# A change to a kernel

A Trainium2 kernel in Tile for eight cores. Each change is traced through the code before it is run; then its result is given, and at the end why.

## The inputs

From the reference program:

~~~python
D_MODEL = 2048
BATCH = 1
SEQ = 256
DEPTH = 1
GRID_W = 64
CTX_LEN = 256
DA_HEADS = 8
DA_HEAD_DIM = 64
DA_V = 2 * DA_HEAD_DIM
MLA_HEADS = 8
MLA_Q_RANK = 512
MLA_KV_RANK = 256
MLA_NOPE = 128
MLA_ROPE = 64
MLA_V = 128
MLA_SCALE = (MLA_NOPE + MLA_ROPE) ** -0.5
ROPE_DIM = 64
ROPE_THETA = 10000.0
FFN_HIDDEN = -(-8 * D_MODEL // (3 * 256)) * 256
Q_BLOCK = 128
EPS = 1e-6
DA_Q_W = DA_HEADS * 2 * DA_HEAD_DIM
DA_K_W = DA_HEADS * 2 * DA_HEAD_DIM
DA_V_W = DA_HEADS * DA_V
_IN_SIZES = (DA_Q_W, DA_K_W, DA_V_W, MLA_Q_RANK, MLA_KV_RANK, MLA_ROPE, D_MODEL, D_MODEL)
_IN_SPLITS = tuple(sum(_IN_SIZES[:i + 1]) for i in range(len(_IN_SIZES) - 1))
IN_W = sum(_IN_SIZES)
kernel_name = "hybrid_diffattn_mla_gated_dit_block"
_drawn_inputs = setup_float32
def setup_float32(seed: int = 0) -> dict:
    key = jax.random.key(0)
    ks = jax.random.split(key, 22)
    f32 = jnp.float32
    def w(k, shape, fan_in):
        return jax.random.normal(k, shape, f32) * fan_in ** -0.5
    def gain(k, shape):
        return 1.0 + 0.02 * jax.random.normal(k, shape, f32)
    return {
        "x": jax.random.normal(ks[0], (BATCH, SEQ, D_MODEL), f32),
        "c": jax.random.normal(ks[1], (BATCH, D_MODEL), f32),
        "ctx": jax.random.normal(ks[2], (BATCH, CTX_LEN, D_MODEL), f32),
        "c_ctx": jax.random.normal(ks[3], (D_MODEL,), f32),
        "w_ada": w(ks[4], (DEPTH, D_MODEL, 6 * D_MODEL), D_MODEL),
        "b_ada": 0.01 * jax.random.normal(ks[5], (DEPTH, 6 * D_MODEL), f32),
        "norm1_g": gain(ks[6], (DEPTH, D_MODEL)),
        "norm2_g": gain(ks[7], (DEPTH, D_MODEL)),
        "w_in": w(ks[8], (DEPTH, D_MODEL, IN_W), D_MODEL),
        "da_lambda": 0.1 * jax.random.normal(ks[9], (DEPTH, 4, DA_HEAD_DIM), f32),
        "da_subln_g": gain(ks[10], (DEPTH, DA_V)),
        "mla_q_norm_g": gain(ks[11], (DEPTH, MLA_Q_RANK)),
        "mla_kv_norm_g": gain(ks[12], (DEPTH, MLA_KV_RANK)),
        "w_uq": w(ks[13], (DEPTH, MLA_Q_RANK, MLA_HEADS * (MLA_NOPE + MLA_ROPE)), MLA_Q_RANK),
        "w_ukv": w(ks[14], (DEPTH, MLA_KV_RANK, MLA_HEADS * (MLA_NOPE + MLA_V)), MLA_KV_RANK),
        "w_o_da": w(ks[15], (DEPTH, DA_HEADS * DA_V, D_MODEL), DA_HEADS * DA_V),
        "w_o_mla": w(ks[16], (DEPTH, MLA_HEADS * MLA_V, D_MODEL), MLA_HEADS * MLA_V),
        "w_out": w(ks[17], (DEPTH, D_MODEL, D_MODEL), D_MODEL),
        "w_ffn_gate": w(ks[18], (DEPTH, D_MODEL, FFN_HIDDEN), D_MODEL),
        "w_ffn_up": w(ks[19], (DEPTH, D_MODEL, FFN_HIDDEN), D_MODEL),
        "w_ffn_down": w(ks[20], (DEPTH, FFN_HIDDEN, D_MODEL), FFN_HIDDEN),
        "final_norm_g": gain(ks[21], (D_MODEL,)),
    }
def setup_float32(seed=0):
    import zlib
    import numpy as np
    out = dict(_drawn_inputs(seed))
    spreads = {}
    factors = {'b_ada': 3.789,
     'norm1_g': 8.0,
     'norm2_g': 3.873,
     'da_lambda': 8.0,
     'da_subln_g': 24.118,
     'mla_q_norm_g': 8.0,
     'mla_kv_norm_g': 8.0,
     'final_norm_g': 7.496}
    for name, (base, spread) in spreads.items():
        noise = np.random.default_rng([zlib.crc32(name.encode()), seed]).standard_normal(out[name].shape)
        drawn = base * np.exp(spread * noise) if base else spread * noise
        out[name] = __import__('jax').numpy.asarray(drawn.astype(out[name].dtype))
    for name, factor in factors.items():
        out[name] = (out[name] * factor).astype(out[name].dtype)
    return out
def setup_inputs():
    return {k: jnp.asarray(v).astype(jnp.bfloat16) for k, v in setup_float32(0).items()}
~~~

## The kernel

This version passes the check below.

~~~python
import contextlib
import numpy as np
import concourse.bass as bass
from concourse import mybir
BF = mybir.dt.bfloat16
F16 = mybir.dt.float16
F32 = mybir.dt.float32
AF = mybir.ActivationFunctionType
ALU = mybir.AluOpType
AX = mybir.AxisListType
EPS = 1e-6
MLA_SCALE = (128 + 64) ** -0.5
DA_SCALE = 64 ** -0.5
CORES = ("core_a", "core_b", "hbm")
GROUPS = [list(range(8))]
def input_shard_spec():
    return {
        "x": (None, None, CORES),
        "ctx": (None, None, CORES),
        "w_uq": (None, None, CORES),
        "w_ukv": (None, None, CORES),
        "w_o_da": (None, None, CORES),
        "w_o_mla": (None, None, CORES),
        "w_out": (None, None, CORES),
        "w_ffn_gate": (None, None, CORES),
        "w_ffn_up": (None, None, CORES),
        "w_ffn_down": (None, CORES, None),
        "norm1_g": (None, CORES),
        "norm2_g": (None, CORES),
        "final_norm_g": (CORES,),
    }
def _tables():
    t = np.arange(256)
    inv = 10000.0 ** (-np.arange(16, dtype=np.float32) / 16)
    row = (t // 64).astype(np.float32)
    col = (t % 64).astype(np.float32)
    cos = np.zeros((64, 256), np.float32)
    sin = np.zeros((64, 256), np.float32)
    for d in range(64):
        pos = row if d < 32 else col
        cos[d] = np.cos(pos * inv[d % 16])
        sin[d] = np.sin(pos * inv[d % 16])
    return cos, sin
def kernel(tc, ins, outs):
    nc = tc.nc
    out = outs[0]
    V, S, G, T = nc.vector, nc.scalar, nc.gpsimd, nc.tensor
    SP = nc.sync
    cos_np, sin_np = _tables()
    d_id = nc.inline_tensor(np.eye(128, dtype=np.float16), name="c_id")
    d_cst = nc.inline_tensor(np.concatenate([cos_np, sin_np], axis=1).astype(np.float16), name="c_cst")
    SYNC = mybir.DependencyInfo(mybir.DependencyClass.Sync, mybir.DependencyReason.DATA)
    chain = []
    def gated(inst, gate):
        if gate is not None:
            tc.add_manual_dep(inst.ins, gate.ins.name, SYNC, reason="an exchange goes first")
        return inst
    def bulk(inst, gate=None):
        gated(inst, gate)
        if len(chain) >= 3:
            tc.add_manual_dep(inst.ins, chain[-3].ins.name, SYNC, reason="keep the DMA queues short for the exchanges")
        chain.append(inst)
        return inst
    with contextlib.ExitStack() as es:
        P = es.enter_context(tc.sbuf_pool(name="P", bufs=1))
        W2 = es.enter_context(tc.sbuf_pool(name="W2", bufs=2))
        PS = es.enter_context(tc.psum_pool(name="PS", bufs=8))
        Ep = es.enter_context(tc.sbuf_pool(name="E", bufs=1))
        ET = mybir.EngineType
        es.enter_context(tc.manual_schedule(engines={ET.SP, ET.PE, ET.Activation, ET.DVE, ET.Pool}))
        def ps(shape, dt=F32):
            return PS.tile(shape, dt, tag="ps", name="ps")
        class Exchange:
            def __init__(self, dsts):
                self.dsts, self.i, self.incs = dsts, 0, []
                self.cc = es.enter_context(contextlib.ExitStack())
                self.h = self.cc.enter_context(tc.collective(replica_groups=GROUPS, shared_outs=dsts, sems=len(dsts)))
            def send(self, src, **pat):
                n_ = len(self.incs)
                pat = pat or dict(repeat="R p f -> S p R f")
                self.incs.append(self.h.remote_dma_broadcast_einops(self.dsts[n_], src, remote_sem=self.h.sems[n_], **pat))
            def wait(self, n=None):
                end = len(self.incs) if n is None else self.i + n
                while self.i < end:
                    self.h.wait_inc(self.h.sems[self.i], self.incs[self.i], acquire=[self.dsts[self.i]])
                    self.i += 1
            def close(self):
                self.wait()
                self.cc.close()
        pid_sp = SP.partition_id()
        xo = P.tile([128, 4, 256], BF, name="xo")
        for i, n_ in ((2, "x"), (0, "ctx")):
            S.dma_start(out=xo[:, i:i + 2, :], in_=ins[n_][0].rearrange("(t p) c -> p t c", p=128))
        id16 = P.tile([128, 128], F16, name="id16")
        S.dma_start(out=id16[:], in_=d_id[:, :])
        stgc = P.tile([32, 128], BF, name="stgc")
        G.dma_start(out=stgc[0:16, :], in_=ins["c"][0, :].rearrange("(k p) -> k p", p=128))
        G.dma_start(out=stgc[16:32, :], in_=ins["c_ctx"][:].rearrange("(k p) -> k p", p=128))
        stgb = P.tile([14, 128], BF, name="stgb")
        S.dma_start(out=stgb[12:14, :], in_=ins["norm1_g"][0, :].rearrange("(b p) -> b p", p=128))
        ssa = P.tile([128, 8, 4], F32, name="ssa")
        hT = Ep.tile([128, 2, 2, 8, 256], F16, name="hT", offset=86528)
        lata = Ep.tile([128, 2, 8, 256], F16, name="lata", offset=102912)
        omla = P.tile([128, 8, 256], BF, name="omla")
        odaa = P.tile([128, 8, 256], BF, name="odaa")
        ma = Ep.tile([128, 2, 8, 256], BF, name="ma", offset=57344)
        ua = P.tile([128, 2, 8, 257], BF, name="ua")
        sta2 = P.tile([128, 8, 2], F32, name="sta2")
        xa = Exchange([ssa[:]] + [hT[:, i // 2, i % 2] for i in range(4)] + [lata[:, 1], lata[:, 0], omla[:], odaa[:], ma[:, 0], ma[:, 1], ua[:, 0], ua[:, 1], sta2[:]])
        stg = P.tile([9, 128], BF, name="stg")
        lam1 = P.tile([1, 4, 64], BF, name="lam1")
        mhalf = P.tile([128, 4], F32, name="mhalf")
        V.memset(mhalf[:], -0.5)
        onesb = P.tile([128, 1], BF, name="onesb")
        V.memset(onesb[:], 1.0)
        ones16 = P.tile([128, 128], BF, name="ones16")
        V.memset(ones16[:], 1.0)
        wd5 = Ep.tile([128, 2048], BF, name="wd5", offset=65536)
        V.memset(wd5[64:128, :], 0.0)
        hh = P.tile([128, 6, 256], BF, name="hh")
        V.memset(hh[64:128, 5, :], 0.0)
        for dst, src in (
            (lam1[:], ins["da_lambda"][0:1, :, :]),
            (stg[0:2, :], ins["norm2_g"][0, :].rearrange("(b p) -> b p", p=128)),
            (stg[2:3, :], ins["da_subln_g"][0:1, :]),
            (stg[3:7, :], ins["mla_q_norm_g"][0, :].rearrange("(s p) -> s p", p=128)),
            (stg[7:9, :], ins["mla_kv_norm_g"][0, :].rearrange("(s p) -> s p", p=128)),
        ):
            G.dma_start(out=dst, in_=src)
        w_ada, w_in = ins["w_ada"], ins["w_in"]
        def ada_load(j, off, gates=(None, None)):
            t = Ep.tile([128, 16, 256], BF, name=f"ada{j}", offset=off)
            for h in range(2):
                bulk(SP.dma_start(
                    out=t[:, 8 * h:8 * h + 8, :],
                    in_=w_ada[0, 1024 * h:1024 * h + 1024, bass.ds(pid_sp * 256 + j * 2048, 256)].rearrange("(k p) c -> p k c", p=128),
                ), gates[h])
            return t
        def win_load(name, c0, stride, n, off, gate=None, halves=None):
            t = Ep.tile([128, 16, n], BF, name=name, offset=off)
            halves = halves or (2 if n > 128 else 1)
            for h in range(halves):
                r = 2048 // halves
                bulk(SP.dma_start(
                    out=t[:, 16 // halves * h:16 // halves * (h + 1), :],
                    in_=w_in[0, r * h:r * (h + 1), bass.ds(pid_sp * stride + c0, n)].rearrange("(k p) c -> p k c", p=128),
                ), gate if h == 0 else None)
            return t
        ada = {}
        ada[1] = ada_load(1, 0)
        SP.dma_start(
            out=stgb[0:12, :],
            in_=ins["b_ada"][0, :].rearrange("(j c) -> j c", j=6)[:, bass.ds(pid_sp * 256, 256)].rearrange("j (b p) -> j b p", p=128),
        )
        def to_columns(rows, n, name):
            pv = ps([128, n], BF)
            T.transpose(pv[:], rows[:], ident[0:n, 0:n])
            v = P.tile([128, n], F32, name=name)
            V.tensor_copy(v[:], pv[:])
            return v
        ident = P.tile([128, 128], BF, name="ident")
        V.tensor_copy(ident[:], id16[:])
        ssx = P.tile([128, 4], F32, name="ssx")
        def own_stats(i):
            junk = W2.tile([128, 256], BF, name="junk")
            return V.scalar_tensor_tensor(junk[:], xo[:, i, :], 1.0, xo[:, i, :], op0=ALU.mult, op1=ALU.mult, accum_out=ssx[:, i:i + 1])
        def warm(n):
            p = ps([128, 256])
            for _ in range(n):
                T.matmul(p[:], ident[:], xo[:, 0, :], start=True, stop=True)
        for i in (2, 3, 0, 1):
            stats_done = own_stats(i)
        vecc = to_columns(stgc, 32, "vecc")
        cth = P.tile([128, 32], F32, name="cth")
        S.activation(cth[:], vecc[:], AF.Tanh, scale=0.5)
        xa.send(ssx[:])
        xa.wait()
        ada[0] = ada_load(0, 8192, (None, stats_done))
        wlat = win_load("wlat", 3072, 128, 128, 40960)
        csil = P.tile([128, 16, 2], F16, name="csil")
        cs2 = P.tile([128, 32], F32, name="cs2")
        V.scalar_tensor_tensor(cs2[:], cth[:], 1.0, vecc[:], op0=ALU.add, op1=ALU.mult)
        V.tensor_scalar(csil[:].rearrange("p k s -> p s k"), cs2[:].rearrange("p (s k) -> p s k", s=2), 0.5, None, op0=ALU.mult)
        csf = P.tile([128, 16], F32, name="csf")
        V.tensor_scalar(csf[:], cs2[:, 0:16], 0.5, None, op0=ALU.mult)
        def ada_mv(j, n, ks=range(16), pp=None):
            pp = pp or [ps([128, 2]) for _ in range(2)]
            for b in range(2):
                for k in ks:
                    T.matmul(pp[b][:, 0:n], ada[j][:, k, b * 128:(b + 1) * 128], csil[:, k, 0:n], start=(k == 0), stop=(k == 15))
            return pp
        msx = P.tile([128, 4], F32, name="msx")
        V.tensor_reduce(msx[:], ssa[:].rearrange("p r t -> p t r"), axis=AX.X, op=ALU.add)
        V.tensor_scalar(msx[:], msx[:], 1.0 / 2048, EPS, op0=ALU.mult, op1=ALU.add)
        rsx = P.tile([128, 4], F32, name="rsx")
        G.tensor_tensor(rsx[:], msx[:], mhalf[:], op=ALU.pow)
        vecb = to_columns(stgb, 14, "vecb")
        bada, g1n = vecb[:, 0:12].rearrange("p (j b) -> p j b", j=6), vecb[:, 12:14]
        modm = P.tile([128, 2, 2, 2], F32, name="modm")
        bt = P.tile([128, 2], F32, name="bt")
        V.tensor_scalar(bt[:], bada[:, 1, :], 1.0, None, op0=ALU.add)
        pp = ada_mv(1, 2)
        dgx = P.tile([128, 4, 128], F16, name="dgx")
        for i in (2, 3, 0, 1):
            V.tensor_scalar(dgx[:, i, :], id16[:], rsx[:, i:i + 1], None, op0=ALU.mult)
        for b in range(2):
            V.tensor_scalar(modm[:, :, 0, b], pp[b][:, 0:2], bt[:, b:b + 1], g1n[:, b:b + 1], op0=ALU.add, op1=ALU.mult)
        pp = ada_mv(0, 2, range(8))
        pt = [ps([128, 512]) for _ in range(2)]
        for i in (2, 3, 0, 1):
            for b in range(2):
                T.matmul(pt[b][:, i * 128:(i + 1) * 128], xo[:, i, b * 128:(b + 1) * 128], dgx[:, i, :], start=True, stop=True)
        ada_mv(0, 2, range(8, 16), pp)
        for b in range(2):
            V.tensor_scalar(modm[:, :, 1, b], pp[b][:, 0:2], bada[:, 0, b:b + 1], None, op0=ALU.add)
        hb = Ep.tile([128, 2, 2, 256], F16, name="hb", offset=113664)
        for st in range(2):
            src = [pt[b][:, (1 - st) * 256:(1 - st) * 256 + 256] for b in range(2)]
            V.tensor_scalar(hb[:, st, 0, :], src[0], modm[:, st, 0, 0:1], modm[:, st, 1, 0:1], op0=ALU.mult, op1=ALU.add)
            hb_done = S.activation(hb[:, st, 1, :], src[1], AF.Identity, bias=modm[:, st, 1, 1:2], scale=modm[:, st, 0, 1:2])
        for i in range(4):
            xa.send(hb[:, i // 2, i % 2, :])
        xa.wait()
        wk = win_load("wk", 1024, 128, 128, 45056, hb_done, 2)
        wuqr = Ep.tile([128, 4, 192], BF, name="wuqr", offset=125440)
        bulk(SP.dma_start(out=wuqr[:], in_=ins["w_uq"][0].rearrange("(s p) c -> p s c", p=128)))
        wukvr = Ep.tile([128, 2, 256], BF, name="wukvr", offset=127488)
        SP.dma_start(out=wukvr[:], in_=ins["w_ukv"][0].rearrange("(s p) c -> p s c", p=128))
        vecg = to_columns(stg, 9, "vecg")
        g2n, gda, gql, gkl = vecg[:, 0:2], vecg[:, 2:3], vecg[:, 3:7], vecg[:, 7:9]
        gda8 = P.tile([128, 1], F32, name="gda8")
        V.tensor_scalar(gda8[:], gda, 0.8, None, op0=ALU.mult)
        lprod = P.tile([1, 2, 64], F32, name="lprod")
        lr = lam1[:].rearrange("p (a b) d -> p a b d", b=2)
        V.tensor_tensor(lprod[:], lr[:, :, 0, :], lr[:, :, 1, :], op=ALU.mult)
        lsum = P.tile([1, 2], F32, name="lsum")
        V.tensor_reduce(lsum[:], lprod[:], axis=AX.X, op=ALU.add)
        lexp = P.tile([1, 2], F32, name="lexp")
        S.activation(lexp[:], lsum[:], AF.Exp)
        nl1 = P.tile([1, 1], F32, name="nl1")
        V.scalar_tensor_tensor(nl1[:], lexp[:, 1:2], -0.2, lexp[:, 0:1], op0=ALU.add, op1=ALU.subtract)
        one1 = P.tile([1, 128], F32, name="one1")
        V.memset(one1[:], 1.0)
        warm(18)
        pl = ps([128, 1])
        T.matmul(pl[:], one1[:], nl1[:], start=True, stop=True)
        nlam = P.tile([128, 1], F32, name="nlam")
        V.tensor_copy(nlam[:], pl[:])
        def proj(w, c0, m, st):
            p = ps([128, 256])
            for b in range(2):
                for R in range(8):
                    T.matmul(p[0:m, :], w[:, 2 * R + b, c0:c0 + m], hT[:, st, b, R, :], start=(b == 0 and R == 0), stop=(b == 1 and R == 7))
            return p
        lat = Ep.tile([128, 2, 256], F16, name="lat", offset=117760)
        kT = Ep.tile([128, 512], F16, name="kT", offset=118784)
        qT = Ep.tile([128, 256], F16, name="qT", offset=122880)
        vda = Ep.tile([128, 4, 128], BF, name="vda", offset=119808)
        p = proj(wlat, 0, 128, 0)
        S.copy(lat[:, 1, :], p[:])
        p = proj(wlat, 0, 128, 1)
        lat_done = V.tensor_copy(lat[:, 0, :], p[:])
        xa.send(lat[:, 1, :])
        xa.send(lat[:, 0, :])
        xa.wait()
        cstt = P.tile([128, 512], F16, name="cstt")
        bulk(SP.dma_start(out=cstt[0:64, :], in_=d_cst[:, :]), lat_done)
        cosT, sinT = cstt[:, 0:256], cstt[:, 256:512]
        rot = P.tile([128, 128], F16, name="rot")
        rotv, idv = (t[:].rearrange("p (g h s) -> p g h s", h=2, s=16) for t in (rot, id16))
        V.tensor_scalar(rotv[:, :, 0, :], idv[:, :, 1, :], -1.0, None, op0=ALU.mult)
        V.tensor_copy(rotv[:, :, 1, :], idv[:, :, 0, :])
        wuq = P.tile([128, 4, 192], F16, name="wuq")
        wukv = P.tile([128, 2, 256], F16, name="wukv")
        wv = win_load("wv", 2048, 128, 128, 49152, None, 2)
        wq = win_load("wq", 0, 128, 128, 53248, None, 2)
        wga = win_load("wga", 3904, 256, 256, 69632)
        wgb = win_load("wgb", 3904 + 2048, 256, 256, 77824)
        womla = P.tile([128, 8, 256], BF, name="womla")
        bulk(SP.dma_start(out=womla[:], in_=ins["w_o_mla"][0, :, :].rearrange("(k p) c -> p k c", p=128)))
        woda = P.tile([128, 8, 256], BF, name="woda")
        bulk(SP.dma_start(out=woda[:], in_=ins["w_o_da"][0, :, :].rearrange("(k p) c -> p k c", p=128)))
        wout = P.tile([128, 16, 256], BF, name="wout")
        for h in range(2):
            bulk(SP.dma_start(out=wout[:, 8 * h:8 * h + 8, :], in_=ins["w_out"][0, 1024 * h:1024 * h + 1024, :].rearrange("(k p) c -> p k c", p=128)))
        ada[2] = ada_load(2, 0)
        def rope_raw(psrc, m):
            raw = W2.tile([128, 256], F16, name="rraw", bufs=3)
            S.copy(raw[0:m, :], psrc)
            return raw
        def rope_rot(raw, m):
            pr = ps([128, 256])
            T.matmul(pr[0:m, :], rot[0:m, 0:m], raw[0:m, :], start=True, stop=True)
            return pr[0:m, :]
        def rope_mix(dst, pa, pr, m):
            t1 = W2.tile([128, 256], F32, name="rt1")
            t2 = W2.tile([128, 256], F32, name="rt2")
            V.tensor_tensor(t1[0:m, :], pa, cosT[0:m, :], op=ALU.mult)
            V.tensor_tensor(t2[0:m, :], pr, sinT[0:m, :], op=ALU.mult)
            V.tensor_tensor(dst, t1[0:m, :], t2[0:m, :], op=ALU.add)
        latx = lata[:, 1]
        for i in range(4):
            V.tensor_scalar(wuq[:, i, :], wuqr[:, i, :], gql[:, i:i + 1], None, op0=ALU.mult)
        pkx, pkc = ps([128, 256]), ps([128, 256])
        for h in range(2):
            for st, p in ((0, pkx), (1, pkc)):
                for k in range(8 * h, 8 * h + 8):
                    T.matmul(p[:], wk[:, k, :], hT[:, st, k % 2, k // 2, :], start=(k == 0), stop=(k == 15))
        rawk = rope_raw(pkx[:], 128)
        S.copy(kT[:, 0:256], pkc[:])
        for i in range(2):
            S.activation(wukv[:, i, :], wukvr[:, i, :], AF.Copy, scale=gkl[:, i:i + 1])
        skv = Ep.tile([128, 2, 2, 256], BF, name="sqkv", offset=113664)
        V.tensor_tensor(skv[:], lata[:, :, 4:6, :], lata[:, :, 4:6, :], op=ALU.mult)
        pqr = ps([64, 256])
        for i in range(4):
            T.matmul(pqr[:], wuq[:, i, 128:192], latx[:, i, :], start=(i == 0), stop=(i == 3))
        rawq = rope_raw(pqr[:], 64)
        pqn = ps([128, 256])
        for i in range(4):
            T.matmul(pqn[:], wuq[:, i, 0:128], latx[:, i, :], start=(i == 0), stop=(i == 3))
        qn = Ep.tile([128, 256], F16, name="qn", offset=123392)
        S.copy(qn[:], pqn[:])
        S.copy(cstt[64:128, :], cstt[0:64, :])
        pkvs = []
        for t in range(4):
            if t % 2 == 0:
                pk2 = ps([128, 2, 256])
            for i in range(2):
                T.matmul(pk2[:, t % 2, :], lata[:, t // 2, 4 + i, (t % 2) * 128:(t % 2) * 128 + 128], wukv[:, i, :],
                         start=(t % 2 == 0 and i == 0), stop=(t % 2 == 1 and i == 1))
            pkvs.append(pk2[:, t % 2, :])
        pst = ps([128, 4])
        for t in range(4):
            for i in range(2):
                T.matmul(pst[:, t:t + 1], skv[:, t // 2, i, (t % 2) * 128:(t % 2) * 128 + 128], onesb[:], start=(i == 0), stop=(i == 1))
        msl = P.tile([128, 6], F32, name="msl")
        rl = P.tile([128, 6], F32, name="rl")
        V.tensor_scalar(msl[:, 2:6], pst[:], 1.0 / 256, EPS, op0=ALU.mult, op1=ALU.add)
        G.tensor_tensor(rl[:, 2:6], msl[:, 2:6], mhalf[:, 0:4], op=ALU.pow)
        kr = Ep.tile([64, 512], F16, name="kr", offset=124416)
        V.tensor_copy(kr[:, 0:256], lata[0:64, 0, 6, :])
        prkr = rope_rot(latx[:, 6, :], 64)
        rope_mix(kr[:, 256:512], latx[0:64, 6, :], prkr, 64)
        vml = Ep.tile([128, 4, 128], BF, name="vml", offset=120832)
        kn = Ep.tile([128, 512], F16, name="kn", offset=121856)
        ktks = []
        for t in range(4):
            ktk = W2.tile([128, 128], F16, name="ktk", bufs=4)
            V.tensor_scalar(ktk[:], pkvs[t][:, 0:128], rl[:, 2 + t:3 + t], None, op0=ALU.mult)
            ktks.append(ktk)
            v = (t + 2) % 4
            S.activation(vml[:, v, :], pkvs[v][:, 128:256], AF.Copy, scale=rl[:, 2 + v:3 + v])
        pr = rope_rot(rawq, 64)
        qr = Ep.tile([64, 256], F16, name="qr", offset=123904)
        rope_mix(qr[:], rawq[0:64, :], pr, 64)
        prk = rope_rot(rawk, 128)
        sq = Ep.tile([128, 4, 256], BF, name="sqq", offset=111104)
        S.activation(sq[:], latx[:, 0:4, :], AF.Square)
        def smax_exp(psc, scale):
            mx = W2.tile([128, 1], F32, name="mx", bufs=6)
            V.tensor_reduce(mx[:], psc[:], axis=AX.X, op=ALU.max)
            nb = W2.tile([128, 1], F32, name="nb", bufs=6)
            V.tensor_scalar(nb[:], mx[:], scale, -1.0, op0=ALU.mult, op1=ALU.mult)
            pe = W2.tile([128, 512], BF, name="pe", bufs=6)
            sm = W2.tile([128, 1], F32, name="sm", bufs=6)
            S.activation(pe[:], psc[:], AF.Exp, bias=nb[:], scale=scale, accum_out=sm[:])
            return pe, sm
        def smax_diag(sm, extra):
            r = W2.tile([128, 1], F32, name="rr", bufs=6)
            V.reciprocal(r[:], sm[:])
            dg = W2.tile([128, 128], BF, name="dg", bufs=6)
            if extra is None:
                V.tensor_scalar(dg[:], ident[:], r[:], None, op0=ALU.mult)
            else:
                V.tensor_scalar(dg[:], ident[:], r[:], extra[:], op0=ALU.mult, op1=ALU.mult)
            return dg
        def transpose_probs(parts, name, off, both_act=False):
            aT = Ep.tile([128, 4, 256], BF, name=name, offset=off)
            for h in range(2):
                pa = ps([128, 2, 256])
                for kk in range(2):
                    kt = 2 * h + kk
                    for t in range(2):
                        for i, (pe, dg) in enumerate(parts[t]):
                            T.matmul(pa[:, kk, t * 128:(t + 1) * 128], pe[:, kt * 128:(kt + 1) * 128], dg[:],
                                     start=(i == 0), stop=(i == len(parts[t]) - 1))
                if h == 0 and not both_act:
                    V.tensor_copy(aT[:, 0:2, :], pa[:])
                else:
                    S.copy(aT[:, 2 * h:2 * h + 2, :], pa[:])
            return aT
        tg = P.tile([128, 4, 256], BF, name="tg")
        gps = {}
        def gate(i, w, c, k0, k1):
            if k0 == 0:
                gps[i] = ps([128, 256])
            for k in range(k0, k1):
                T.matmul(gps[i][:], w[:, k, c * 128:(c + 1) * 128], hT[:, 0, k % 2, k // 2, :], start=(k == 0), stop=(k == 15))
            if k1 == 16:
                S.activation(tg[:, i, :], gps[i][:], AF.Tanh, scale=0.5)
        pvs = ps([128, 4, 128])
        def vproj(h, i):
            for k in range(8 * h, 8 * h + 8):
                T.matmul(pvs[:, i, :], hT[:, 1 - i // 2, k % 2, k // 2, (i % 2) * 128:(i % 2) * 128 + 128], wv[:, k, :],
                         start=(i == 0 and k == 0), stop=(i == 3 and k == 15))
            if h == 1 and i == 3:
                S.copy(vda[:], pvs[:])
        for i in range(4):
            vproj(0, i)
        ptk = ps([128, 512], F16)
        for t in range(4):
            T.transpose(ptk[:, t * 128:(t + 1) * 128], ktks[t][:], id16[:])
        V.tensor_copy(kn[:], ptk[:])
        rope_mix(kT[:, 256:512], rawk[:], prk, 128)
        vproj(1, 0)
        vproj(1, 1)
        pst = ps([128, 2])
        for t in range(2):
            for i in range(4):
                T.matmul(pst[:, t:t + 1], sq[:, i, t * 128:(t + 1) * 128], onesb[:], start=(i == 0), stop=(i == 3))
        V.tensor_scalar(msl[:, 0:2], pst[:], 1.0 / 512, EPS, op0=ALU.mult, op1=ALU.add)
        G.tensor_tensor(rl[:, 0:2], msl[:, 0:2], mhalf[:, 0:2], op=ALU.pow)
        rq = P.tile([128, 2], F32, name="rq")
        V.tensor_scalar(rq[:], rl[:, 0:2], MLA_SCALE, None, op0=ALU.mult)
        vproj(1, 2)
        vproj(1, 3)
        psm = []
        for t in range(2):
            psc = ps([128, 512])
            T.matmul(psc[:], qn[:, t * 128:(t + 1) * 128], kn[:], start=True, stop=False)
            T.matmul(psc[:], qr[:, t * 128:(t + 1) * 128], kr[:], start=False, stop=True)
            psm.append(psc)
        em = [smax_exp(psm[t], rq[:, t:t + 1]) for t in range(2)]
        pq = ps([128, 256])
        for k in range(16):
            T.matmul(pq[:], wq[:, k, :], hT[:, 0, k % 2, k // 2, :], start=(k == 0), stop=(k == 15))
        raw = rope_raw(pq[:], 128)
        gate(0, wga, 0, 0, 4)
        dm = [smax_diag(em[t][1], None) for t in range(2)]
        pr = rope_rot(raw, 128)
        rope_mix(qT[:], raw[:], pr, 128)
        aTm = transpose_probs([[(em[t][0], dm[t])] for t in range(2)], "aTm", 127488, True)
        def da_scores(t):
            r = []
            for s in range(2):
                psc = ps([128, 512])
                T.matmul(psc[:], qT[64 * s:64 * s + 64, t * 128:(t + 1) * 128], kT[64 * s:64 * s + 64, :], start=True, stop=True)
                r.append(psc)
            return r
        gate(0, wga, 0, 4, 8)
        ed = [smax_exp(p, DA_SCALE) for t in range(2) for p in da_scores(t)]
        gate(0, wga, 0, 8, 16)
        po = ps([128, 256])
        for kt in range(4):
            T.matmul(po[:], vml[:, kt, :], aTm[:, kt, :], start=(kt == 0), stop=(kt == 3))
        oml = P.tile([128, 256], BF, name="oml")
        S.copy(oml[:], po[:])
        xa.send(oml[:])
        dd = [smax_diag(ed[i][1], nlam if i % 2 else None) for i in range(4)]
        gate(1, wga, 1, 0, 16)
        gate(2, wgb, 0, 0, 8)
        aT = transpose_probs([[(ed[2 * t][0], dd[2 * t]), (ed[2 * t + 1][0], dd[2 * t + 1])] for t in range(2)], "aTd", 125440)
        gate(2, wgb, 0, 8, 13)
        msd = P.tile([128, 2], F32, name="msd")
        pos = []
        for t in range(2):
            po = ps([128, 128])
            for kt in range(4):
                T.matmul(po[:], aT[:, kt, t * 128:(t + 1) * 128], vda[:, kt, :], start=(kt == 0), stop=(kt == 3))
            junk = W2.tile([128, 128], BF, name="junk2")
            S.activation(junk[:], po[:], AF.Square, accum_out=msd[:, t:t + 1])
            pos.append(po)
        V.tensor_scalar(msd[:], msd[:], 1.0 / 128, EPS, op0=ALU.mult, op1=ALU.add)
        rsd = P.tile([128, 2], F32, name="rsd")
        G.tensor_tensor(rsd[:], msd[:], mhalf[:, 0:2], op=ALU.pow)
        xa.wait()
        ons = []
        for t in range(2):
            on = W2.tile([128, 128], BF, name="on")
            V.tensor_scalar(on[:], pos[t][:], rsd[:, t:t + 1], None, op0=ALU.mult)
            ons.append(on)
        gate(2, wgb, 0, 13, 16)
        gate(3, wgb, 1, 0, 10)
        pt = ps([128, 256], BF)
        for t in range(2):
            T.transpose(pt[:, t * 128:(t + 1) * 128], ons[t][:], ident[:])
        oda = P.tile([128, 256], BF, name="oda")
        oda_done = V.tensor_scalar(oda[:], pt[:], gda8[:], None, op0=ALU.mult)
        xa.send(oda[:])
        ada[4] = ada_load(4, 8192, (oda_done, None))
        gate(3, wgb, 1, 10, 16)
        pt = ps([128, 2, 256], BF)
        for b in range(2):
            for t in range(2):
                T.transpose(pt[:, b, t * 128:(t + 1) * 128], xo[:, 2 + t, b * 128:(b + 1) * 128], ident[:])
        xoT = P.tile([128, 2, 256], BF, name="xoT")
        V.tensor_copy(xoT[:], pt[:])
        m2 = Ep.tile([128, 2, 256], F32, name="m2", offset=118784)
        pbs = {}
        def merge_b(b, k0, k1):
            if k0 == 0:
                pbs[b] = ps([128, 256])
            for k in range(k0, k1):
                T.matmul(pbs[b][:], womla[:, k, b * 128:(b + 1) * 128], omla[:, k, :], start=(k == 0), stop=(k == 7))
            if k1 == 8:
                V.scalar_tensor_tensor(m2[:, b, :], tg[:, 2 + b, :], 1.0, pbs[b][:], op0=ALU.add, op1=ALU.mult)
        merge_b(0, 0, 8)
        merge_b(1, 0, 4)
        m1 = Ep.tile([128, 2, 256], F32, name="m1", offset=115712)
        xa.wait()
        wgu0 = Ep.tile([128, 16, 512], BF, name="wgu0", offset=28672)
        wgu1 = Ep.tile([128, 16, 896], BF, name="wgu1", offset=0)
        def ffn_load(tl, c0, n_, up, gate=None, hs=(0, 1)):
            w = ins["w_ffn_up"] if up else ins["w_ffn_gate"]
            for h in hs:
                bulk(SP.dma_start(
                    out=tl[:, 8 * h:8 * h + 8, up * n_:(up + 1) * n_],
                    in_=w[0, 1024 * h:1024 * h + 1024, c0:c0 + n_].rearrange("(k p) c -> p k c", p=128),
                ), gate if h == hs[0] else None)
        m = P.tile([128, 2, 256], BF, name="m")
        for b in range(2):
            if b == 1:
                merge_b(1, 4, 8)
            pa = ps([128, 256])
            for k in range(8):
                T.matmul(pa[:], woda[:, k, b * 128:(b + 1) * 128], odaa[:, k, :], start=(k == 0), stop=(k == 7))
            V.scalar_tensor_tensor(m1[:, b, :], tg[:, b, :], 1.0, pa[:], op0=ALU.add, op1=ALU.mult)
            m_done = V.tensor_tensor(m[:, b, :], m1[:, b, :], m2[:, b, :], op=ALU.add)
            xa.send(m[:, b, :])
        xa.wait()
        ada[3] = ada_load(3, 16384, (m_done, None))
        ffn_load(wgu0, 0, 256, 0)
        g1h = P.tile([128, 2], F32, name="g1h")
        A2 = P.tile([128, 2], F32, name="A2")
        u = P.tile([128, 2, 257], BF, name="u")
        pp = ada_mv(2, 1)
        for b in range(2):
            V.tensor_scalar(g1h[:, b:b + 1], pp[b][:, 0:1], bada[:, 2, b:b + 1], 0.5, op0=ALU.add, op1=ALU.mult)
        x1 = Ep.tile([128, 2, 256], F32, name="x1", offset=123904)
        sx = Ep.tile([128, 2, 256], BF, name="sx", offset=125952)
        pp = ada_mv(4, 1)
        for b in range(2):
            V.tensor_scalar(A2[:, b:b + 1], pp[b][:, 0:1], bada[:, 4, b:b + 1], 1.0, op0=ALU.add, op1=ALU.add)
        V.tensor_tensor(A2[:], A2[:], g2n, op=ALU.mult)
        gA = P.tile([128, 2], F32, name="gA")
        V.tensor_tensor(gA[:], A2[:], g1h[:], op=ALU.mult)
        xoA = Ep.tile([128, 2, 256], F32, name="xoA", offset=121856)
        for b in range(2):
            V.tensor_scalar(xoA[:, b, :], xoT[:, b, :], A2[:, b:b + 1], None, op0=ALU.mult)
        warm(3)
        pws = [ps([128, 256]) for _ in range(2)]
        def w_out(b):
            for o in range(2):
                for R in range(8):
                    T.matmul(pws[o][:], wout[:, 2 * R + b, o * 128:(o + 1) * 128], ma[:, b, R, :], start=(b == 0 and R == 0), stop=(b == 1 and R == 7))
        w_out(0)
        w_out(1)
        for o in range(2):
            V.scalar_tensor_tensor(u[:, o, 0:256], pws[o][:], gA[:, o:o + 1], xoA[:, o, :], op0=ALU.mult, op1=ALU.add)
        pp = ada_mv(3, 1)
        for o in range(2):
            V.tensor_scalar(u[:, o, 256:257], pp[o][:, 0:1], bada[:, 3, o:o + 1], None, op0=ALU.add)
            xa.send(u[:, o, :])
        for o in range(2):
            V.scalar_tensor_tensor(x1[:, o, :], pws[o][:], g1h[:, o:o + 1], xoT[:, o, :], op0=ALU.mult, op1=ALU.add)
            S.activation(sx[:, o, :], x1[:, o, :], AF.Square)
        def row_sums(sqt, name):
            pst = ps([128, 2])
            for t in range(2):
                for b in range(2):
                    T.matmul(pst[:, t:t + 1], sqt[:, b, t * 128:(t + 1) * 128], onesb[:], start=(b == 0), stop=(b == 1))
            dst = P.tile([128, 2], F32, name=name)
            return dst, V.tensor_copy(dst[:], pst[:])
        def row_rstd(sta, name):
            sr = P.tile([128, 2], F32, name=name + "r")
            V.tensor_reduce(sr[:], sta[:].rearrange("p r t -> p t r"), axis=AX.X, op=ALU.add)
            V.tensor_scalar(sr[:], sr[:], 1.0 / 2048, EPS, op0=ALU.mult, op1=ALU.add)
            rr = P.tile([128, 2], F32, name=name + "rr")
            G.tensor_tensor(rr[:], sr[:], mhalf[:, 0:2], op=ALU.pow)
            return rr
        warm(8)
        st2, st2_done = row_sums(sx, "st2")
        xa.send(st2[:])
        warm(11)
        ffn_load(wgu0, 0, 256, 1, st2_done)
        ffn_load(wgu1, 256, 448, 0, None, (0,))
        xa.wait(1)
        x1h = Ep.tile([128, 2, 256], BF, name="x1h", offset=121856)
        V.tensor_copy(x1h[:], x1[:])
        wg5 = Ep.tile([128, 16, 128], BF, name="wg5", offset=111360)
        def ffn_half(p, i, up, h, by_block=False):
            for n_ in range(8):
                k = 2 * n_ + h if by_block else 8 * h + n_
                if i < 2:
                    w = wgu0[:, k, up * 256 + i * 128:up * 256 + i * 128 + 128]
                elif i < 5:
                    c = up * 448 + (i - 2) * 128
                    w = wgu1[:, k, c:c + 128]
                else:
                    w = wg5[:, k, :]
                T.matmul(p[:], w, ua[:, k % 2, k // 2, :], start=(h == 0 and n_ == 0), stop=(h == 1 and n_ == 7))
        rb = Ep.tile([128, 256], F32, name="rb", offset=126976)
        def ffn_evac(i, pg, pu):
            bg = W2.tile([128, 2], F32, name="bg")
            zg = W2.tile([128, 256], F32, name="zg")
            sg = W2.tile([128, 256], F32, name="sg")
            zu = W2.tile([128, 256], F32, name="zu")
            V.tensor_copy(bg[:, 0:1], pg[:, 256:257])
            V.tensor_tensor(zg[:], pg[:, 0:256], rb[:], op=ALU.mult)
            if i < 5:
                S.activation(sg[:], zg[:], AF.Silu, bias=bg[:, 0:1])
                V.tensor_copy(bg[:, 1:2], pu[:, 256:257])
                V.tensor_tensor(zu[:], pu[:, 0:256], rb[:], op=ALU.mult)
                V.scalar_tensor_tensor(hh[:, i, :], zu[:], bg[:, 1:2], sg[:], op0=ALU.add, op1=ALU.mult)
            else:
                S.activation(sg[64:128, :], zg[0:64, :], AF.Silu, bias=bg[0:64, 0:1])
                V.scalar_tensor_tensor(hh[0:64, 5, :], zg[64:128, :], bg[64:128, 0:1], sg[64:128, :], op0=ALU.add, op1=ALU.mult)
        acc = {(i, up): ps([128, 257]) for i in range(2) for up in range(2)}
        for b in range(2):
            for i in range(2):
                ffn_half(acc[i, 0], i, 0, b, True)
            if b == 0:
                xa.wait(1)
        ffn_load(wgu1, 256, 448, 0, None, (1,))
        ffn_load(wgu1, 256, 448, 1)
        wd = Ep.tile([128, 5, 2048], BF, name="wd", offset=45056)
        wdown = ins["w_ffn_down"]
        ada[5] = Ep.tile([128, 16, 256], BF, name="ada5", offset=86528)
        for h in range(2):
            cols = slice(1024 * h, 1024 * h + 1024)
            for k0, k1 in ((0, 3), (3, 5)):
                bulk(SP.dma_start(out=wd[:, k0:k1, cols], in_=wdown[0, 128 * k0:128 * k1, cols].rearrange("(k p) c -> p k c", p=128)))
            bulk(SP.dma_start(out=wd5[0:64, cols], in_=wdown[0, 640:704, cols]))
            bulk(SP.dma_start(
                out=ada[5][:, 8 * h:8 * h + 8, :],
                in_=w_ada[0, 1024 * h:1024 * h + 1024, bass.ds(pid_sp * 256 + 5 * 2048, 256)].rearrange("(k p) c -> p k c", p=128),
            ))
        gfr = P.tile([128, 256], BF, name="gfr")
        SP.dma_start(out=gfr[:], in_=ins["final_norm_g"][:].rearrange("(o c) -> o c", o=1).broadcast_to([128, 256]))
        xa.close()
        r2 = row_rstd(sta2, "n2")
        dgh = W2.tile([128, 2, 128], BF, name="dgh", bufs=1)
        dgl = W2.tile([128, 2, 128], BF, name="dgl", bufs=1)
        for t in range(2):
            V.tensor_scalar(dgh[:, t, :], ident[:], r2[:, t:t + 1], None, op0=ALU.mult)
            V.scalar_tensor_tensor(dgl[:, t, :], ident[:], r2[:, t:t + 1], dgh[:, t, :], op0=ALU.mult, op1=ALU.subtract)
        for h in range(2):
            for i in range(2):
                ffn_half(acc[i, 1], i, 1, h)
        prb = ps([128, 256])
        for t in range(2):
            for i, dg in enumerate((dgh, dgl)):
                T.matmul(prb[:, t * 128:(t + 1) * 128], ones16[:], dg[:, t, :], start=(i == 0), stop=(i == 1))
        V.tensor_copy(rb[:], prb[:])
        ffn_evac(0, acc[0, 0], acc[0, 1])
        ffn_evac(1, acc[1, 0], acc[1, 1])
        mids = [[ps([128, 257]) for _ in range(2)] for _ in range(3)]
        for up in range(2):
            for h in range(2):
                for i in range(2, 5):
                    ffn_half(mids[i - 2][up], i, up, h)
                    if up == 1 and h == 1:
                        if i == 2:
                            V.tensor_copy(wg5[:, :, 0:64], wgu1[:, :, 384:448])
                            V.tensor_copy(wg5[:, :, 64:128], wgu1[:, :, 832:896])
                        ffn_evac(i, mids[i - 2][0], mids[i - 2][1])
        p = ps([128, 257])
        for b in range(2):
            ffn_half(p, 5, 0, b)
        ffn_evac(5, p, p)
        PIECES = ((0, 128), (128, 64), (192, 64))
        dra, ya, sta, ygs, osb, dps = [], [], [], [], [], []
        for i, (lo, n) in enumerate(PIECES):
            dra.append(Ep.tile([128, 8, 2 * n], BF, name=f"dra{i}", offset=94720 + 32 * lo))
            dps.append(Ep.tile([128, 8, 2 * n], BF, name=f"dp{i}", offset=69632 + 32 * lo))
            ya.append(Ep.tile([n, 8, 256], BF, name=f"ya{i}", offset=4096 * i))
            osb.append(Ep.tile([n, 2048], BF, name=f"osb{i}", offset=12288 + 4096 * i))
            ygs.append(P.tile([n, 256], BF, name=f"yg{i}"))
            sta.append(P.tile([n, 8, 2], F32, name=f"sta3{i}"))
        rstd = [None] * len(PIECES)
        xc = Exchange([dra[0][:], dra[1][:], sta[0][:], ya[0][:], dra[2][:], sta[1][:], ya[1][:], sta[2][:], ya[2][:]])
        g2v = P.tile([128, 2], F32, name="g2v")
        dg2 = P.tile([128, 2, 128], F16, name="dg2")
        def down(i, g0, g1):
            lo, n = PIECES[i]
            per = 512 // n
            ng = 16 // per
            dflat = dps[i][:].rearrange("p s f -> p (s f)")
            for g in range(g0, g1):
                if i == 0 and g == 0:
                    pds = [ps([128, 512]) for _ in range(2)]
                    for ks in (range(5), (5,)):
                        for o in range(8):
                            for k in ks:
                                w = wd[:, k, o * 128:(o + 1) * 128] if k < 5 else wd5[:, o * 128:(o + 1) * 128]
                                T.matmul(pds[o // 4][:, (o % 4) * 128:(o % 4 + 1) * 128], w, hh[:, k, lo:lo + n],
                                         start=(k == 0 and o % 4 == 0), stop=(k == 5 and o % 4 == 3))
                    S.copy(dflat[:, 0:512], pds[0][:])
                    S.copy(dflat[:, 512:1024], pds[1][:])
                    continue
                if i == 0 and g == 1:
                    continue
                halves = 2 if g == ng - 1 else 1
                pd = [ps([128, 512 // halves]) for _ in range(halves)]
                for q in range(per):
                    dst = pd[q * halves // per][:, (q % (per // halves)) * n:(q % (per // halves) + 1) * n]
                    o = g * per + q
                    for k in range(6):
                        w = wd[:, k, o * 128:(o + 1) * 128] if k < 5 else wd5[:, o * 128:(o + 1) * 128]
                        T.matmul(dst, w, hh[:, k, lo:lo + n], start=(k == 0), stop=(k == 5))
                if g < ng - 1:
                    S.copy(dflat[:, g * 512:(g + 1) * 512], pd[0][:])
                else:
                    S.copy(dflat[:, g * 512:g * 512 + 256], pd[0][:])
                    (V.tensor_copy if i == 2 else S.copy)(dflat[:, g * 512 + 256:(g + 1) * 512], pd[1][:])
            if g1 == ng:
                xc.send(dps[i][:], rearrange="R p S f -> S p R f")
        def total_res(i):
            lo, n = PIECES[i]
            pq = [ps([n, 128]) for _ in range(2)]
            for b in range(2):
                T.matmul(pq[b][:], x1h[:, b, lo:lo + n], ident[:], start=True, stop=False)
            return pq
        def total(i, pq):
            lo, n = PIECES[i]
            st = P.tile([n, 2], F32, name=f"st3{i}")
            for b in range(2):
                for R in range(8):
                    T.matmul(pq[b][:], dra[i][:, R, b * n:(b + 1) * n], dg2[:, b, :], start=False, stop=(R == 7))
                junk = W2.tile([128, 256], BF, name="junk")
                S.activation(junk[0:n, 0:128], pq[b][:], AF.Square, accum_out=st[:, b:b + 1])
                V.tensor_tensor(ygs[i][:, b * 128:(b + 1) * 128], pq[b][:], gfr[0:n, b * 128:(b + 1) * 128], op=ALU.mult)
            xc.send(st[:])
            xc.send(ygs[i][:])
        def scale(i):
            n = PIECES[i][1]
            sr = P.tile([n, 1], F32, name=f"sr3{i}")
            V.tensor_reduce(sr[:], sta[i][:].rearrange("p r t -> p (r t)"), axis=AX.X, op=ALU.add)
            V.tensor_scalar(sr[:], sr[:], 1.0 / 2048, EPS, op0=ALU.mult, op1=ALU.add)
            rr = P.tile([n, 1], F32, name=f"rr3{i}")
            G.tensor_tensor(rr[:], sr[:], mhalf[0:n, 0:1], op=ALU.pow)
            rstd[i] = rr
        def store(i):
            lo, n = PIECES[i]
            yflat = ya[i][:].rearrange("p r c -> p (r c)")
            V.tensor_scalar(osb[i][:, 0:1600], yflat[:, 0:1600], rstd[i][:], None, op0=ALU.mult)
            S.activation(osb[i][:, 1600:2048], yflat[:, 1600:2048], AF.Copy, scale=rstd[i][:])
            SP.dma_start(out=out[0, lo:lo + n, :], in_=osb[i][:])
        sum5 = [Ep.tile([128, 256], F16, name=f"sum5{j}", offset=24576 + 512 * j) for j in range(2)]
        acc5 = [Ep.tile([128, 256], F32, name=f"acc5{j}", offset=25600 + 1024 * j) for j in range(2)]
        for k in range(16):
            j = k % 2
            dst = sum5[j] if k >= 14 else acc5[j]
            if k < 2:
                V.tensor_scalar(dst[:], ada[5][:, k, :], csf[:, k:k + 1], None, op0=ALU.mult)
            else:
                V.scalar_tensor_tensor(dst[:], ada[5][:, k, :], csf[:, k:k + 1], acc5[j][:], op0=ALU.mult, op1=ALU.add)
        down(0, 0, 4)
        down(1, 0, 2)
        pp = [ps([128, 1]) for _ in range(2)]
        for b in range(2):
            for j in range(2):
                T.matmul(pp[b][:], sum5[j][:, b * 128:(b + 1) * 128], onesb[:], start=(j == 0), stop=(j == 1))
        for b in range(2):
            V.tensor_scalar(g2v[:, b:b + 1], pp[b][:, 0:1], bada[:, 5, b:b + 1], None, op0=ALU.add)
        for b in range(2):
            V.tensor_scalar(dg2[:, b, :], id16[:], g2v[:, b:b + 1], None, op0=ALU.mult)
        down(2, 0, 1)
        xc.wait(1)
        total(0, total_res(0))
        down(2, 1, 2)
        xc.wait(1)
        total(1, total_res(1))
        pq = total_res(2)
        xc.wait(1)
        scale(0)
        xc.wait(1)
        store(0)
        xc.wait(1)
        total(2, pq)
        xc.wait(1)
        scale(1)
        xc.wait(2)
        scale(2)
        store(1)
        xc.close()
        store(2)
~~~

## The check

Each version is built for the chip and then run in the instruction-level simulator with its race detector on. The run must end, and the outputs must be finite and agree with the reference within bounds. A version can fail by a data race, a semaphore race, a deadlock, NaN or inf, wrong values, a read of memory that it has not written, or a refusal by the build. The simulator fills memory that was never written with NaN and refuses most reads of bytes that still belong to an earlier tile. Tile gives a tile its slot at its first write; tiles of one tag take their slots in the order in which the code first writes them, while other ready work may be reordered; a deadlock over slots is found when the kernel is built. The race detector takes semaphore waits and drains, with what follows from them, as order. Queue order serves between TensorE's matmuls and transposes, except in the row-tile case below; on another engine it does not order a compute instruction's write after an earlier compute instruction's read, whatever the distance. It also counts as data races, when nothing orders them, two engines on one PSUM bank and 32-partition quadrant, reads included; two matmuls from different row tiles of one tiling mode into one bank and quadrant; and two Pool instructions in which different Q7 cores both read or both write the same 16 partitions, the cores being counted from each operand's start partition. A wait on an engine's compute instruction covers its earlier compute instructions. Most reads of SBUF or PSUM bytes last written under another tensor's name are refused, padding included.

## Change 1, to the kernel above

~~~diff
--- before.py
+++ after.py
@@ -757,7 +757,7 @@
             else:
                 V.scalar_tensor_tensor(dst[:], ada[5][:, k, :], csf[:, k:k + 1], acc5[j][:], op0=ALU.mult, op1=ALU.add)
         down(0, 0, 4)
-        down(1, 0, 2)
+        down(1, 0, 1)
         pp = [ps([128, 1]) for _ in range(2)]
         for b in range(2):
             for j in range(2):
@@ -766,17 +766,18 @@
             V.tensor_scalar(g2v[:, b:b + 1], pp[b][:, 0:1], bada[:, 5, b:b + 1], None, op0=ALU.add)
         for b in range(2):
             V.tensor_scalar(dg2[:, b, :], id16[:], g2v[:, b:b + 1], None, op0=ALU.mult)
+        down(1, 1, 2)
+        xc.wait(1)
+        total(0, total_res(0))
         down(2, 0, 1)
         xc.wait(1)
-        total(0, total_res(0))
+        scale(0)
+        xc.wait(1)
         down(2, 1, 2)
+        store(0)
         xc.wait(1)
         total(1, total_res(1))
         pq = total_res(2)
-        xc.wait(1)
-        scale(0)
-        xc.wait(1)
-        store(0)
         xc.wait(1)
         total(2, pq)
         xc.wait(1)
~~~

### Trace

1. The diff, in order.
   - Hunk 1: `down(1, 0, 2)` becomes `down(1, 0, 1)`, so only group 0 of piece 1 goes before the `g2v`/`dg2` work. It touches `ps` tiles and `dps[1]`.
   - Hunk 2a: `down(1, 1, 2)` is added after `dg2`, then one `xc.wait(1)` and `total(0, total_res(0))`, now ahead of `down(2, 0, 1)`.
   - Hunk 2b: after `down(2, 0, 1)` come `xc.wait(1)`, `scale(0)`, `xc.wait(1)`, `down(2, 1, 2)`, `store(0)`, `xc.wait(1)`, `total(1, ...)`. These touch `sta[0]`, `ya[0]` and semaphores by index.
   - Hunk 2c: the old `xc.wait(1)`, `scale(0)`, `xc.wait(1)`, `store(0)` before `total(2, pq)` are removed.

2. Does the split of `down(1)` keep its groups? With n = 64, `per = 512 // 64 = 8` and `ng = 2`. `down(1, 0, 1)` runs g = 0: one [128, 512] tile, copied to `dflat[:, 0:512]`, and `g1 == ng` is 1 == 2, so nothing is sent. `down(1, 1, 2)` runs g = 1: two [128, 256] tiles, copied to columns 512:768 and 768:1024, then the send. All 1024 columns of `dps[1]` are written before the send, so this closes.

3. Do sends still meet their destinations? `send` takes `self.dsts[n_]` with `n_ = len(self.incs)`. The list is 0 `dra[0]`, 1 `dra[1]`, 2 `sta[0]`, 3 `ya[0]`, 4 `dra[2]`, 5 `sta[1]`, 6 `ya[1]`, 7 `sta[2]`, 8 `ya[2]`. The new sends are: `down(0)` 0, `down(1, 1, 2)` 1, `total(0)` 2 and 3, `down(2, 1, 2)` 4, `total(1)` 5 and 6, `total(2)` 7 and 8. Every index matches.

4. Do the waits precede the reads? `wait(1)` sets `end = self.i + 1` and acquires exactly `self.dsts[self.i]`. Running the counter over the new text:
   - First wait: i = 0, acquires `dra[0]`; `total(0)` reads `dra[0]`. Good.
   - Second wait, after `down(2, 0, 1)`: i = 1, acquires `dra[1]`. Then `scale(0)` reads `sta[0]`, index 2, which is not acquired.
   - Third wait: i = 2, acquires `sta[0]`, after its reader. Then `store(0)` reads `ya[0]`, index 3, which is not acquired.
   - Fourth wait: i = 3, acquires `ya[0]`, again after its reader. `total(1)` reads `dra[1]`, acquired at the second.
   - Fifth: i = 4, `dra[2]`, then `total(2)`. Good.
   - Sixth: i = 5, `sta[1]`, then `scale(1)`. Then `wait(2)` takes 6 and 7, then `scale(2)` and `store(1)`; `close` takes 8, then `store(2)`. Good.

5. Can something else order `scale(0)` after the arrival of `sta[0]`? Its first line is `V.tensor_reduce(sr[:], sta[i][:]...)`. The only writers of `sta[0]` are the eight cores' remote copies started by `xc.send(st[:])` in `total(0)`. No memset or local copy writes `sta[0]`. The printed wait on `sems[2]` is placed after the reduce. The wait on `sems[1]` covers the earlier `dra[1]` traffic only, and the Trainium skill's DMA page says that only a transfer's own full completion count shows that its data has landed.

6. What does the reduce find there? In the old text two waits stood between `total(1)` and `scale(0)`'s use, the first being index 2. Now the reduce can run when its VectorE turn comes, close behind `total(0)`'s last `tensor_tensor`, and the send of `st` starts only around then. The DMA page puts a fixed cost of about 2 µs on a transfer. `sta[0]` is a fresh tile of pool `P`, so the [128, 8, 2] bytes have never been written when read. The later remote writes also stand unordered against this read.

7. `store(0)` has the same defect: `ya[0]` is at offset 0 of `E`, where `wgu1` lay, so an early read meets bytes still under the earlier tile's name.

8. PSUM: moving `total_res(0)` and `down(2, 0, 1)` only permutes `ps` tiles. Each is copied or reduced by ScalarE or VectorE, and none of those readers waits on a later allocation. `pq` of `total_res(2)` is held only across the wait for `dra[2]`, already sent. No cycle over slots appears.

9. Weighing: indices of sends hold, while the waits are one short at `scale(0)` and at `store(0)`. The earliest fault is the read of `sta[0]` before any arrival. The same missing order could be reported as a data race with the remote write; but the read comes first in time and touches unwritten bytes. The forecast is a refused read of unwritten memory, with a data race as the nearest alternative.

Verdict before the run: it reads memory that it has not written, or goes out of bounds (chance of passing: 3 in 100).

### Result

The version failed with a data race.

~~~text
concourse.bass_interp.WorkerRaceCondition: Worker process crashed during simulation: 2 (exit code 1), 3 (exit code 1), 4 (exit code 1), 5 (exit code 1), 6 (exit code 1), 7 (exit code 1), 8 (exit code 1)
Worker 2 raised bass_rust.RaceCondition: Multi-core race on sta30_1426: prior op issued by core 1, current op issued by core 1 (detected on core 1)
READ(sta30_1426) without proper synchronization with prior op WRITE(sta30_1426) that updates collective_2_88 to 18, but this READ only waited on collective_2_88 >= 16.
Prior Instruction I-1711 :  PL RemoteDMABroadcastHostgenTriggerAnt wait:S[Activation_88]>=53 out=[dt.float32@sta30_1426_set:[[16, 128], [1, 16]]] in=[dt.float32@st30_1688_set:[[2, 128], [1, 2]]] contiguous_bytes=8 remote_sem=103 remote_sem_name=collective_2_88 local_sem_update=SyncUpdate(sync_type='semaphore', id=137, ant_name='DMAHOSTGEN2_88', update_mode='sem-add-imm', update_value=16, update_reg=None) src_stride_d=0 src_stride_i=262144 src_stride_j=0 dst_stride_s=8 dst_stride_i=262144 dst_stride_j=0 dim_i=128 dim_j=1 dst_shared=False cce=0 cce_dtype=0 replica_group_size=8 port_peer_only=Fal [cut]
Current Instruction I-1765 : DVE TensorReduce wait:S[DMAHOSTGEN2_88]>=80 out=[dt.float32@sr30_1764_set:[[1, 128], [1, 1]]] in=[dt.float32@sta30_1426_set:[[16, 128], [1, 16]]] op=AluOpType.add axis=AxisListType.X  update:S[DVE_88]++1 layer=timed_kernel
Prior Instruction Traceback:
File "kernel.py", line 771, in kernel
total(0, total_res(0))
File "kernel.py", line 734, in total
xc.send(st[:])
File "kernel.py", line 81, in send
self.incs.append(self.h.remote_dma_broadcast_einops(self.dsts[n_], src, remote_sem=self.h.sems[n_], **pat))
~~~

## Trying a fix

Step 4 found this: `sta30` is `sta[0]`, DVE I-1765 is the reduce of `scale(0)`, Pool I-1711 the unacquired send. The 16 on `collective_2_88` is likely the earlier exchange's total, 18 the first sender's addition. `scale(0)` needs two waits; `store(0)` then gets `ya[0]`, and the following wait is surplus.

~~~diff
--- before.py
+++ after.py
@@ -771,10 +771,9 @@
         total(0, total_res(0))
         down(2, 0, 1)
-        xc.wait(1)
+        xc.wait(2)
         scale(0)
         xc.wait(1)
         down(2, 1, 2)
         store(0)
-        xc.wait(1)
         total(1, total_res(1))
         pq = total_res(2)
~~~

The waits now acquire 0 before `total(0)`, 1 and 2 before `scale(0)`, 3 before `store(0)`, 4 before `total(2, pq)`, 5 before `scale(1)`, and 6 and 7 before `scale(2)`; `close` takes 8. Every index is sent before its wait, and `total(1)` still has `dra[1]`. The queues keep each send ahead of its dependents, so no cycle appears. A hidden fault in the moved `down(2)` work remains possible, but the PSUM tiles are unchanged by the patch. Chance of passing: 92 in 100.

The patched version passed the check.

The pass confirms that slots 1 and 2 before `scale(0)` and slot 3 before `store(0)` close the race; the patched version was not run on a chip. The patch cures the fault and keeps the change's order of work. `wait_inc` executes nothing, so the earlier declaration for `dra[1]` holds up no engine by itself; `total(1)`'s reads of `dra[1]` still wait for its count. The extra slot could equally be taken before `total(0)`, since `dra[1]` is already sent. No hunk was tested alone.

## Why change 1 failed

By the settled facts of the tools, of this core's accesses to a buffer in `acquire=` only the later ones wait for its count, and `Exchange.wait` takes slots strictly in order. Before the change, the wait for slot 2 stood ahead of `scale(0)`.

On a chip this does harm: the reduce may sum peers' statistics that have not landed, and the DMA page says that only the full count shows landed data. No chip run is shown.

The trace in hindsight. Step 4 reached the cause; the class went wrong in steps 6 and 9. Step 6 says "the [128, 8, 2] bytes have never been written when read", taking the reduce to run ahead of every send. But `send` passes `self.dsts[n_]` as the destination, so the core's own send stands as an earlier writer of `sta[0]`. The message shows that trigger with `sta30_1426` as its output, and the reduce waiting on `DMAHOSTGEN2_88`, the name of the trigger's local semaphore. What stayed unordered is the remote write into `sta[0]` against this read, which had waited on `collective_2_88` only up to 16. So data race should have ranked above an unwritten read.

Step 6 also miscounts: in the kernel before the change one wait, for slot 2, stands between `total(1, ...)` and `scale(0)`.

Step 7's claim about old `wgu1` bytes has the same weakness, and no run reported it. Its missing order for `ya[0]` is real by the code, and the patched version supplies that order by taking slot 3 before `store(0)`.

To carry over. When `xc.wait` calls are moved among sends and readers, list for each reader the slot index it needs and the last slot acquired before it. A read of a remote destination whose own slot is not acquired before it, and which nothing else orders against the arrivals, is open to a data race, or to a refused read where the bytes are not yet written, even where it follows this core's own send.
